# A change to a kernel

A Trainium2 kernel in Tile. Each change is traced through the code before it is run; then its result is given, and at the end why.

## The inputs

From the reference program:

~~~python
D_MODEL = 1024
BATCH = 1
SEQ = 1024
DEPTH = 1
CHUNK = 64
EPS = 1e-6
N_MOD = 6
D_HGRN = 512
D_S5 = 256
D_LRU = 256
D_MIX = D_HGRN + D_S5 + D_LRU
HGRN_HEADS = 4
HGRN_DK = D_HGRN // HGRN_HEADS
S5_GROUP = 16
S5_GROUPS = D_S5 // S5_GROUP
S5_STATE = 64
S5_DT_MIN = 0.001
S5_DT_MAX = 0.1
LRU_BLOCKS = 4
LRU_BLOCK = D_LRU // LRU_BLOCKS
CONV_W = 4
LRU_C = 8.0
PEER_HEADS = 8
N_KEYS = 128
N_EXPERTS = N_KEYS * N_KEYS
PEER_DQ = 256
PEER_TOPK = 16
PEER_BLOCK = 128
IN_COLS = 4 * D_HGRN + D_S5 + 2 * D_LRU
IN_SPLITS = (D_HGRN, 2 * D_HGRN, 3 * D_HGRN, 4 * D_HGRN, 4 * D_HGRN + D_S5, 4 * D_HGRN + D_S5 + D_LRU)
kernel_name = 'hybrid_hgrn2_s5_rglru_peer_adaln'
~~~

The reference program's inputs, by name, type and shape:

~~~text
x: float32 [1, 1024, 1024]
c: float32 [1, 1024]
w_mod: float32 [1, 1024, 6144]
b_mod: float32 [1, 6144]
g_mix: float32 [1, 1024]
w_in: float32 [1, 1024, 2816]
hgrn_lb_logits: float32 [1, 512]
s5_a_re: float32 [1, 16, 64]
s5_a_im: float32 [1, 16, 64]
s5_b_re: float32 [1, 16, 64, 16]
s5_b_im: float32 [1, 16, 64, 16]
s5_c_re: float32 [1, 16, 16, 64]
s5_c_im: float32 [1, 16, 16, 64]
s5_log_dt: float32 [1, 16]
s5_d: float32 [1, 256]
s5_w_glu: float32 [1, 256, 256]
s5_b_glu: float32 [1, 256]
lru_conv_w: float32 [1, 4, 256]
lru_conv_b: float32 [1, 256]
lru_w_a: float32 [1, 4, 64, 64]
lru_b_a: float32 [1, 256]
lru_w_x: float32 [1, 4, 64, 64]
lru_b_x: float32 [1, 256]
lru_lambda: float32 [1, 256]
g_branch: float32 [1, 1024]
w_out: float32 [1, 1024, 1024]
g_ffn: float32 [1, 1024]
peer_w_q: float32 [1, 1024, 2048]
peer_sub_keys: float32 [1, 2, 128, 128]
peer_u: float32 [1, 16384, 1024]
peer_v: float32 [1, 16384, 1024]
g_final: float32 [1024]
~~~

## The kernel

This version passes the check below. Parts that the changes do not touch are left out, as marked.

~~~python
from contextlib import ExitStack
from itertools import chain
import math
import concourse.bass as bass
import concourse.tile as tile
from concourse import mybir
from concourse._compat import with_exitstack
from concourse.masks import make_identity
F32 = mybir.dt.float32
I32 = mybir.dt.int32
U32 = mybir.dt.uint32
U8 = mybir.dt.uint8
F32R = mybir.dt.float32r
AF = mybir.ActivationFunctionType
OP = mybir.AluOpType
AX = mybir.AxisListType
SEQ = 1024
DM = 1024
KT = DM // 128
EPS = 1e-6
BLOCKS = [1, 2, 2, 2, 1]
NTILE = SEQ // 128
DSET = [1, 2, 3, 4]
ND = len(DSET) * 128
TBM = 256
GT = 16
GA = 8
AGB = 3
SB = 4
OB = 2
GK = 2
PS = 3
PH = 1
PW = 2
DEFER = ()
LM = 1
S5G = (1, 3, 5, 7)
RTG = (1, 3, 5, 7)
GM = 2
GB = 0
UP = (0, 1)
UPN = 3
SG = 4
WB = 6
NQ = 4
UHB = 4
UB = 3
WPB = 3
MV = (0,0)
GT2 = 1
RF = 4
RB = 5
EB = 3
PLAN = [("F", 0), ("P", 0, None), ("F", 1), ("F", 2), ("G", 2), ("F", 3), ("G", 2), ("F", 4), ("P", None, 0), ("P", 5, None),
        ("D",), ("P", 6, 5), ("P", 7, 6), ("P", None, 7), ("E",)]
NH = 4
HP = 8
TOPK = 16
NS = HP * TOPK
NK = 128
CANDS = [(a, TOPK // (a + 1)) for a in range(TOPK)]
NCAND = sum(n for _, n in CANDS)
SEG8 = [((0, 8, 1), 0), ((8, 4, 1), 16), ((12, 2, 1), 24), ((14, 2, 1), 29), ((16, 1, 1), 33), ((17, 3, 2), 36)]
NC8 = 20
NEG = -3.0e38
COL_Q, COL_F, COL_I, COL_G, COL_U, COL_X, COL_Z = 0, 512, 1024, 1536, 2048, 2304, 2560
VECS = [("c", 8), ("b_mod", 48), ("g_mix", 8), ("g_branch", 8), ("g_ffn", 8), ("hgrn_lb_logits", 4),
# ... lines 68 to 70 left out
def trunk(ctx, tc, x, c, w_mod, b_mod, g_mix, w_in, hgrn_lb_logits, s5_a_re, s5_a_im, s5_b_re, s5_b_im,
# ... lines 72 to 75 left out
    V, S, G, P_, D = nc.vector, nc.scalar, nc.gpsimd, nc.tensor, nc.sync
    src = {"c": c, "b_mod": b_mod, "g_mix": g_mix, "g_branch": g_branch, "g_ffn": g_ffn,
           "hgrn_lb_logits": hgrn_lb_logits, "s5_d": s5_d, "s5_b_glu": s5_b_glu, "lru_conv_b": lru_conv_b,
           "lru_b_a": lru_b_a, "lru_b_x": lru_b_x, "lru_lambda": lru_lambda, "lru_conv_w": lru_conv_w,
           "s5_a_re": s5_a_re, "s5_a_im": s5_a_im}
    x, w_mod, w_in, w_out, w_q = x[0], w_mod[0], w_in[0], w_out[0], peer_w_q[0]
    u_tab, v_tab, out = peer_u[0], peer_v[0], out[0]
    keep = ctx.enter_context(tc.tile_pool(name="keep", bufs=1))
    pk_ = ctx.enter_context(tc.tile_pool(name="pk", bufs=2))
    rp = ctx.enter_context(tc.tile_pool(name="rp", bufs=RF))
    rctx, fctx = ExitStack(), ExitStack()
    rows_, turn = [rp] * RF, [0]
    sm = rctx.enter_context(tc.tile_pool(name="sm", bufs=2))
    ps = fctx.enter_context(tc.tile_pool(name="ps", bufs=PS, space=bass.MemoryType.PSUM))
    pg_ = fctx.enter_context(tc.tile_pool(name="pg", bufs=GK, space=bass.MemoryType.PSUM))
    ph = fctx.enter_context(tc.tile_pool(name="ph", bufs=PH, space=bass.MemoryType.PSUM))
    pw = fctx.enter_context(tc.tile_pool(name="pw", bufs=PW, space=bass.MemoryType.PSUM))
    const = fctx.enter_context(tc.tile_pool(name="const", bufs=1))
    wp = fctx.enter_context(tc.tile_pool(name="wp", bufs=WPB))
    hp_ = fctx.enter_context(tc.tile_pool(name="hp", bufs=2))
    pp = fctx.enter_context(tc.tile_pool(name="pp", bufs=1))
    t2 = fctx.enter_context(tc.tile_pool(name="t2", bufs=2))
    gp = fctx.enter_context(tc.tile_pool(name="gp", bufs=1))
    sfp = fctx.enter_context(tc.tile_pool(name="sf", bufs=2))
    def bank():
        return ps.tile([128, 512], F32, name="bank")
    def T4():
        return t2.tile([128, 1024], F32, name="s5", bufs=SB)
    def T2():
        return t2.tile([128, 512], F32, name="t2")
    def TS():
        return T4()[:, 0:512]
    def CS():
        return t2.tile([128, 2, TBM], F32, name="lr", bufs=4).rearrange("p a t -> p (a t)")
    def tile_n(pool, name, shape, n, **kw):
        return pool.tile([128] + shape[:-1] + [TBM], F32, name=name, **kw)[(slice(None),) * len(shape) + (slice(0, n),)]
    def mm(o, l, r, st, sp):
        P_.matmul(o, l, r, start=st, stop=sp)
    ident = keep.tile([128, 128], F32, name="ident")
    make_identity(nc, ident)
    ones = const.tile([128, 128], F32, name="ones")
    V.memset(ones, 1.0)
    epsc = keep.tile([128, 1], F32, name="epsc")
    V.memset(epsc, EPS)
    iof = keep.tile([128, 128], F32, name="iof")
    G.iota(iof, [[1, 128]], base=0, channel_multiplier=0, allow_small_or_imprecise_dtypes=True)
    rows = TS()[:, 0:128]
    V.memset(rows, 0.0)
    col = {}
    r0 = 0
    for nm, n in VECS:
# ... lines 127 to 129 left out
        elif nm in ("s5_a_re", "s5_a_im"):
            ap = ap[0].rearrange("(k two) s -> k (two s)", two=2)
        else:
            ap = ap.rearrange("o (k p) -> (o k) p", p=128)
        S.dma_start(out=rows[r0:r0 + n], in_=ap)
        col[nm] = r0
        r0 += n
    cols = const.tile([128, 128], F32, name="cols")
    b0 = bank()
    P_.transpose(b0[:, 0:128], rows, ident)
    V.tensor_copy(cols, b0[:, 0:128])
    def cv(nm, i=0, n=None):
        a = col[nm] + i
        return cols[:, a:a + (1 if n is None else n)]
    cond = const.tile([128, KT], F32, name="cond")
    S.activation(cond, cv("c", 0, 8), AF.Silu)
    mod = const.tile([128, 48], F32, name="mod")
    def load_w(w, c0):
        t = wp.tile([128, KT, 128], F32, name="w")
        D.dma_start(out=t, in_=w[:, c0:c0 + 128].rearrange("(k p) n -> p k n", p=128))
        return t
    def load_w2(w, k0, c0):
        t = wp.tile([128, 2, 512], F32, name="w")
        D.dma_start(out=t, in_=w[k0 * 128:(k0 + 2) * 128, c0:c0 + 512].rearrange("(k p) n -> p k n", p=128))
        return t
# ... lines 155 to 157 left out
        for k0 in range(0, KT, 2):
# ... lines 159 to 171 left out
    def mod_cols(a):
        pm = mod_rows(a, MV[0] if a < 16 else MV[1])
        for i in range(4):
            jk = TS()[:, 0:128]
            V.scalar_tensor_tensor(jk, pm[:, i * 128:i * 128 + 128], 1.0, ident, op0=OP.mult, op1=OP.mult,
                                   accum_out=mod[:, a + i:a + i + 1])
        V.tensor_tensor(mod[:, a:a + 4], mod[:, a:a + 4], cv("b_mod", a, 4), OP.add)
    gmod = const.tile([128, KT], F32, name="gmod")
    def load_x(t, q=D):
        xt = T4()
        q.dma_start(out=xt, in_=x[t * 128:(t + 1) * 128])
        return xt
    def rstd_rows(ss, n, p=""):
        sm_ = pk_ if p else sfp
        r = sm_.tile([128, 1], F32, name=p + "rs")
        S.activation(r, ss, AF.Sqrt, bias=epsc, scale=1.0 / n)
        r2 = sm_.tile([128, 1], F32, name=p + "rs2")
        V.reciprocal(r2, r)
        return r2
    def rstd_newton(ss, n):
        nw = pk_.tile([128, 3], F32, name="nw")
        a, y, t = [nw[:, i:i + 1] for i in range(3)]
        V.tensor_scalar(a, ss, 1.0 / n, EPS, op0=OP.mult, op1=OP.add)
        V.tensor_single_scalar(t.bitcast(I32), a.bitcast(I32), 1, OP.arith_shift_right)
        V.tensor_scalar(y.bitcast(I32), t.bitcast(I32), -1.0, float(0x5F3759DF), op0=OP.mult, op1=OP.add)
        for _ in range(4):
            V.scalar_tensor_tensor(t, y, a, y, op0=OP.mult, op1=OP.mult)
            V.tensor_scalar(t, t, -0.5, 1.5, op0=OP.mult, op1=OP.add)
            V.tensor_tensor(y, y, t, OP.mult)
        return y
    def sumsq(xt, scr, p=""):
        ss = (pk_ if p else sfp).tile([128, 1], F32, name=p + "ss")
        S.activation(scr, xt, AF.Square, accum_out=ss)
        return ss
    lbt = const.tile([128, 4, 4], F32, name="lbt")
# ... lines 207 to 211 left out
    lb = const.tile([128, 4], F32, name="lb")
    V.tensor_tensor(lb, lbt[:, 3], lbt[:, 3], OP.subtract)
    lb1 = const.tile([128, 4], F32, name="lb1")
    V.tensor_scalar(lb1, lb, -1.0, 1.0, op0=OP.mult, op1=OP.add)
    state = const.tile([128, NH, 128], F32, name="state")
    V.memset(state, 0.0)
    s5s = const.tile([128, 2, 8], F32, name="s5s")
    V.memset(s5s, 0.0)
    xc_tail = const.tile([128, 2, 3], F32, name="xc_tail")
    V.memset(xc_tail, 0.0)
    lru_h = const.tile([128, 2], F32, name="lru_h")
# ... lines 223 to 228 left out
    gff = const.tile([128, KT], F32, name="gff")
    def bc_row(nm, a):
        t = (keep if nm == "gt2" else const).tile([128, DM], F32, name=nm)
        for half in range(2):
            hs = slice(half * 512, half * 512 + 512)
            c0 = a * 128 + half * 512
            br = T2()
            D.dma_start(out=br, in_=b_mod[:, c0:c0 + 512].to_broadcast([128, 512]))
            V.tensor_tensor(t[:, hs], mod_rows(a + 4 * half, MV[1]), br, OP.add)
            yield
        bcast[nm] = t
    def late_mod():
        yield from bc_row("gt1", 16)
        for a in (24, 28, 32, 36):
            mod_cols(a)
            yield
        V.scalar_tensor_tensor(gff, mod[:, 32:40], 1.0, cv("g_ffn", 0, 8), op0=OP.add, op1=OP.mult)
    def branch_norm(y, ks, n):
        TB = y[0].shape[-1]
        sq = [None] * len(ks)
        pb = bank()
        for i, k in enumerate(ks):
            s_ = TS()[:, 0:TB]
            S.activation(s_, y[k], AF.Square)
            mm(pb[:, 0:TB], ones, s_, i == 0, i == len(ks) - 1)
        r = TS()[:, 0:TB]
        S.activation(r, pb[:, 0:TB], AF.Sqrt, bias=epsc, scale=1.0 / n)
        V.reciprocal(r, r)
        for k in ks:
            V.scalar_tensor_tensor(y[k], y[k], cv("g_branch", k), r, op0=OP.mult, op1=OP.mult)
    def norm_x(xt):
        xn = T4()
        r = rstd_rows(sumsq(xt, xn), DM)
        S.activation(xn, xt, AF.Copy, scale=r)
        return xn
    def norm_T(xn, hT, j, sc_, sh_):
        for half in range(2):
            bk = bank()
            for k in range(4):
                kk = 4 * half + k
                P_.transpose(bk[:, k * 128:k * 128 + 128], xn[:, kk * 128:kk * 128 + 128], ident)
            for k in range(4):
                kk = 4 * half + k
                S.activation(hT[:, kk, j * 128:j * 128 + 128], bk[:, k * 128:k * 128 + 128], AF.Identity,
                             bias=sh_[:, kk:kk + 1], scale=sc_[:, kk:kk + 1])
    later, side = [], []
    def front(t0, NT):
        TB = 128 * NT
        hT = tile_n(hp_, "hT", [KT, TB], TB)
        for j in range(NT):
            xn = norm_x(load_x(t0 + j, S if t0 == 0 else D))
            yield
            norm_T(xn, hT, j, gmod, mod[:, 0:8])
        yield
        steps = [0]
        def proj(c0):
            w = load_w(w_in, c0)
            bk = bank()
            for k in range(KT):
                mm(bk[:, 0:TB], w[:, k], hT[:, k], k == 0, k == KT - 1)
            return bk[:, 0:TB]
        f = tile_n(pp, "f", [NH, TB], TB)
        q = tile_n(pp, "q", [NH, TB], TB)
        kk_ = tile_n(pp, "kk_", [NH, TB], TB)
        v = pp.tile([128, TBM // 128, 512], F32, name="v")
        u = tile_n(pp, "u", [2, TB], TB)
        xc = pp.tile([128, 2, TBM + 3], F32, name="xc")[:, :, 0:TB + 3]
        zg = tile_n(pp, "zg", [2, TB], TB)
        for h in range(NH):
            S.activation(f[:, h], proj(COL_F + 128 * h), AF.Sigmoid)
        for h in range(NH):
            S.activation(f[:, h], f[:, h], AF.Identity, bias=lb[:, h:h + 1], scale=lb1[:, h:h + 1])
        S.activation(kk_, f, AF.Identity, bias=ones[:, 0:1], scale=-1.0)
        for h in range(NH):
            S.activation(q[:, h], proj(COL_Q + 128 * h), AF.Silu)
        vb = [bank() for _ in range(NT)]
        for k0 in range(0, KT, 2):
            w = load_w2(w_in, k0, COL_I)
            for j in range(NT):
                for k in range(2):
                    mm(vb[j], hT[:, k0 + k, j * 128:j * 128 + 128], w[:, k], k0 + k == 0, k0 + k == KT - 1)
        for j in range(NT):
            S.copy(v[:, j], vb[j])
        V.tensor_copy(xc[:, :, 0:3], xc_tail)
        for i in range(2):
            S.copy(u[:, i], proj(COL_U + 128 * i))
        for i in range(2):
            S.copy(xc[:, i, 3:], proj(COL_X + 128 * i))
        V.tensor_copy(xc_tail, xc[:, :, TB:TB + 3])
        for i in range(2):
            S.activation(zg[:, i], proj(COL_Z + 128 * i), AF.Gelu_apprx_tanh)
        yield
        E_ = G if t0 in S5G else V
        def s5_parts():
            ys = tile_n(t2, "ys", [2, TB], TB, bufs=1)
            for cc in range(NT):
                cs_ = slice(cc * 128, cc * 128 + 128)
                for qg in range(2):
                    yield
                    kq = slice(4 * qg, 4 * qg + 4)
                    w = T4().rearrange("p (r k t) -> p r k t", r=2, k=4)
                    x_ = T4().rearrange("p (r k t) -> p r k t", r=2, k=4)
                    pb = [bank().rearrange("p (k t) -> p k t", k=4) for _ in range(2)]
                    for j in range(4):
                        for ri in range(2):
                            mm(pb[ri][:, j], bT[:, ri, 4 * qg + j], u[:, qg, cs_], True, True)
                    rc = rotc[:, kq].unsqueeze(1).to_broadcast([128, 2, 4, 128])
                    rs = rots[:, kq].unsqueeze(1).to_broadcast([128, 2, 4, 128])
                    for ri in range(2):
                        V.tensor_tensor(x_[:, ri], pb[ri], rots[:, kq], OP.mult)
                        V.tensor_tensor(w[:, ri], pb[ri], rotc[:, kq], OP.mult)
                    V.tensor_tensor(w[:, 0], w[:, 0], x_[:, 1], OP.add)
                    V.tensor_tensor(w[:, 1], w[:, 1], x_[:, 0], OP.subtract)
                    V.tensor_tensor(w[:, :, :, 0], w[:, :, :, 0], s5s[:, :, kq], OP.add)
                    dk_ = dec[:, kq].rearrange("p k t -> p (k t)")
                    for ri in range(2):
                        wf = w[:, ri].rearrange("p k t -> p (k t)")
                        V.tensor_tensor_scan(wf, dk_, wf, 0.0, OP.mult, OP.add)
                    E_.tensor_tensor(x_, w, rc, OP.mult)
                    E_.tensor_tensor(w, w, rs, OP.mult)
                    V.tensor_tensor(s5s[:, 0, kq], x_[:, 0, :, 127], w[:, 1, :, 127], OP.subtract)
                    V.tensor_tensor(s5s[:, 1, kq], x_[:, 1, :, 127], w[:, 0, :, 127], OP.add)
                    V.tensor_tensor(s5s[:, :, kq], s5s[:, :, kq], mag[:, kq].unsqueeze(1).to_broadcast([128, 2, 4]), OP.mult)
                    py = bank()
                    for j in range(4):
                        js = slice(32 * j, 32 * j + 32)
                        mm(py[js, 0:128], cT[:, 0, qg, js], x_[:, 0, j], True, False)
                        mm(py[js, 0:128], cT[:, 1, qg, js], x_[:, 1, j], False, False)
                        mm(py[js, 0:128], cT[:, 2, qg, js], w[:, 1, j], False, False)
                        mm(py[js, 0:128], cT[:, 1, qg, js], w[:, 0, j], False, True)
                    V.scalar_tensor_tensor(ys[:, qg, cs_], u[:, qg, cs_], cv("s5_d", qg), py[:, 0:128],
                                           op0=OP.mult, op1=OP.add)
            yield
            S.activation(ys, ys, AF.Gelu_apprx_tanh)
            for qo in range(2):
                pg = bank()
                for qi in range(2):
                    mm(pg[:, 0:TB], wglu[:, qi, qo * 128:qo * 128 + 128], ys[:, qi], qi == 0, qi == 1)
                S.activation(u[:, qo], pg[:, 0:TB], AF.Sigmoid, bias=cv("s5_b_glu", qo))
            V.tensor_tensor(u, u, ys, OP.mult)
        def lru_parts():
            xv = tile_n(t2, "lr", [2, TB], TB, bufs=4)
            ga = tile_n(t2, "lr", [2, TB], TB, bufs=4)
            gi = tile_n(t2, "lr", [2, TB], TB, bufs=4)
            aw = tile_n(t2, "lr", [2, TB], TB, bufs=4)
            for i in range(2):
                V.tensor_scalar(xv[:, i], xc[:, i, 0:TB], cv("lru_conv_w", i), cv("lru_conv_b", i),
                                op0=OP.mult, op1=OP.add)
                for w in range(1, 4):
                    V.scalar_tensor_tensor(xv[:, i], xc[:, i, w:w + TB], cv("lru_conv_w", 2 * w + i), xv[:, i],
                                           op0=OP.mult, op1=OP.add)
            yield
            for i in range(2):
                pg = bank()
                mm(pg[:, 0:TB], bd[:, i], xv[:, i], True, True)
                mm(pg[:, TB:2 * TB], bd[:, 2 + i], xv[:, i], True, True)
                S.activation(ga[:, i], pg[:, 0:TB], AF.Sigmoid, bias=cv("lru_b_a", i))
                S.activation(gi[:, i], pg[:, TB:2 * TB], AF.Sigmoid, bias=cv("lru_b_x", i))
            for i in range(2):
                S.activation(aw[:, i], ga[:, i], AF.Tanh, scale=spp[:, i:i + 1])
                S.activation(ga[:, i], ga[:, i], AF.Exp, scale=spn[:, i:i + 1])
            yield
            V.tensor_tensor(gi, gi, xv, OP.mult)
            S.activation(xv, ga, AF.Square)
            V.scalar_tensor_tensor(aw, xv, 1.0, aw, op0=OP.add, op1=OP.mult)
            S.activation(aw, aw, AF.Sqrt)
            V.tensor_tensor(gi, gi, aw, OP.mult)
            for i in range(2):
                V.tensor_tensor_scan(xv[:, i], ga[:, i], gi[:, i], lru_h[:, i:i + 1], OP.mult, OP.add)
                V.tensor_copy(lru_h[:, i:i + 1], xv[:, i, TB - 1:TB])
            V.tensor_tensor(zg, xv, zg, OP.mult)
            yield
        yh = f
        cks = [slice(cc * 128, cc * 128 + 128) for cc in range(NT)]
        scT = []
        for cc in range(NT):
            sc_ = t2.tile([128, NH, 128], F32, name="scT", bufs=2)
            G.memset(sc_, 0.0)
            scT.append(sc_)
        def level(m):
            for _ in range(2 if t0 else LM):
                if side and steps[0] < 16:
                    next(side[0], None)
                    steps[0] += 1
            for cc in range(NT):
                pk = ph.tile([128, NH, 128], F32, name="pk")
                for h in range(NH):
                    mm(pk[:, h], kk_[:, h, cks[cc]], q[:, h, cks[cc]], True, True)
                V.copy_predicated(scT[cc], masks[:, m].unsqueeze(1).to_broadcast([128, NH, 128]), pk)
        parts = chain(lru_parts(), s5_parts())
        level(0)
        next(parts, None)
        V.tensor_tensor(q, q, f, OP.mult)
        pr = f
        for m in range(7):
            level(m + 1)
            next(parts, None)
            bs = 1 << m
            n = TB // (2 * bs)
            qv = q.rearrange("p h (n e b) -> p h n e b", e=2, b=bs)[:, :, :, 1]
            kv = kk_.rearrange("p h (n e b) -> p h n e b", e=2, b=bs)[:, :, :, 0]
            prv = pr.rearrange("p h (n e) -> p h n e", e=2)
            prn = sfp.tile([128, NH, TBM // (2 * bs)], F32, name=f"pr{m}", bufs=1)[:, :, 0:n]
            if bs == 1:
                qv, kv = qv[:, :, :, 0], kv[:, :, :, 0]
                V.tensor_tensor(qv, qv, prv[:, :, :, 0], OP.mult)
                V.tensor_tensor(kv, kv, prv[:, :, :, 1], OP.mult)
            else:
                V.tensor_tensor(qv, qv, prv[:, :, :, 0].unsqueeze(3).to_broadcast([128, NH, n, bs]), OP.mult)
                V.tensor_tensor(kv, kv, prv[:, :, :, 1].unsqueeze(3).to_broadcast([128, NH, n, bs]), OP.mult)
            V.tensor_tensor(prn, prv[:, :, :, 0], prv[:, :, :, 1], OP.mult)
            pr = prn
        for cc in range(NT):
            cs_ = cks[cc]
            po = bank()
            for h in range(NH):
                hs = slice(h * 128, h * 128 + 128)
                mm(po[:, hs], v[:, cc, hs], scT[cc][:, h], True, False)
                mm(po[:, hs], state[:, h], q[:, h, cs_], False, True)
            pt = bank()
            for h in range(NH):
                P_.transpose(pt[:, h * 128:h * 128 + 128], kk_[:, h, cs_], ident)
            kt = T2()
            S.copy(kt, pt)
            pst = bank()
            for h in range(NH):
                hs = slice(h * 128, h * 128 + 128)
                mm(pst[:, hs], kt[:, hs], v[:, cc, hs], True, True)
            for h in range(NH):
                V.scalar_tensor_tensor(state[:, h], state[:, h], pr[:, h, cc:cc + 1], pst[:, h * 128:h * 128 + 128],
                                       op0=OP.mult, op1=OP.add)
            sq = T2()
            S.activation(sq, po, AF.Square)
            o_ = T2()
            S.copy(o_, po)
            pn = bank()
            mm(pn, ones, sq, True, True)
            rn = T2()
            S.activation(rn, pn, AF.Sqrt, bias=epsc, scale=1.0 / 128)
# ... lines 468 to 470 left out
        for _ in parts:
# ... lines 472 to 494 left out
        h2T = tile_n(hp_, "hT", [KT, TB], TB)
# ... lines 496 to 511 left out
    def product_keys(t0, NT, h2T):
        TB = 128 * NT
        vals = [sm.tile([128, 16, TOPK], F32, name="vals", bufs=2) for _ in range(NT)]
        inds = [sm.tile([128, 16, TOPK], U32, name="inds", bufs=2) for _ in range(NT)]
        E_ = G if t0 in RTG else V
        rs = [(sm.tile([128, HP, TOPK], F32, name="best"), sm.tile([128, HP, TOPK], F32, name="ef")) for _ in range(NT)]
        eids = [None if t0 + j in DSET else pk_.tile([128, HP * TOPK], I32, name="eid", bufs=EB) for j in range(NT)]
        for hpi in range(2 * HP):
            w = load_w(w_q, hpi * 128)
            bk = pw.tile([128, 512], F32, name="wq")
# ... lines 522 to 524 left out
            qT = t2.tile([128, TBM], F32, name="qT", bufs=2)[:, 0:TB]
# ... lines 526 to 528 left out
            sc = t2.tile([128, TBM], F32, name="sc", bufs=2)[:, 0:TB]
# ... lines 530 to 542 left out
        for j in range(NT):
            res.append(route(rs[j], eids[j], DSET.index(t0 + j) if t0 + j in DSET else None))
            if t0 + j in DSET:
                later.append((DSET.index(t0 + j), res[-1][0]))
        for j in range(NT):
            toks[t0 + j] = (t0 + j, None, *res[j])
    def top16(vo, io, s_, n):
        rest = sm.tile([128, n], F32, name=f"rest{n}")
        V.max(vo[:, 0:8], s_)
        V.max_index(io[:, 0:8], vo[:, 0:8], s_)
        V.match_replace(rest, vo[:, 0:8], s_, NEG)
        V.max(vo[:, 8:16], rest)
        V.max_index(io[:, 8:16], vo[:, 8:16], rest)
    def route_part(vals, inds, E_, r, h0):
        hs, HH = slice(h0, h0 + 4), 4
        vv = vals[:, 2 * h0:2 * h0 + 8].rearrange("p (h e) k -> p h e k", e=2)
        fi = sm.tile([128, 8, TOPK], F32, name="fi", bufs=2)
# ... lines 560 to 562 left out
        cand = sm.tile([128, HH, NCAND], F32, name="cand", bufs=2)
        cidx = sm.tile([128, HH, NCAND], F32, name="cidx", bufs=2)
        o = 0
        for a, n in CANDS:
            if n > 1:
                for dst, s_ in ((cand, vv), (cidx, fv)):
                    V.tensor_tensor(dst[:, :, o:o + n], s_[:, :, 1, 0:n],
                                    s_[:, :, 0, a:a + 1].to_broadcast([128, HH, n]), OP.add)
                o += n
        m = NCAND - o
        for dst, s_ in ((cand, vv), (cidx, fv)):
            V.tensor_tensor(dst[:, :, o:], s_[:, :, 0, TOPK - m:], s_[:, :, 1, 0:1].to_broadcast([128, HH, m]), OP.add)
        cid8 = sm.tile([128, HH, NC8], F32, name="cid8", bufs=2)
        for (o, n, d), p0 in SEG8:
            G.tensor_copy(cid8[:, :, o:o + n], cidx[:, :, p0:p0 + (n - 1) * d + 1:d])
        best, ef = r
        pos = sm.tile([128, HH, TOPK], U32, name="pos", bufs=2)
        for h in range(HH):
            top16(best[:, h0 + h], pos[:, h], cand[:, h], NCAND)
        pf = sm.tile([128, HH, TOPK], F32, name="pf", bufs=2)
        V.tensor_copy(pf, pos)
        if E_ is V:
            for h in range(HH):
                for k in range(TOPK):
                    io, ci, n = (io8, cid8, NC8) if k < 8 else (io50, cidx, NCAND)
                    jk = sm.tile([128, NCAND], F32, name="jk")
                    V.scalar_tensor_tensor(jk[:, 0:n], io, pf[:, h, k:k + 1], ci[:, h], op0=OP.is_equal, op1=OP.mult,
                                           accum_out=ef[:, h0 + h, k:k + 1])
            return
        for k0, hn, io, ci, n in ((0, 4, io8, cid8, NC8), (8, 2, io50, cidx, NCAND)):
            for h in range(0, HH, hn):
                sh = [128, hn, 8, n]
                oh = sm.tile([128, 2 * 8 * NCAND], F32, name="oh", bufs=1)[:, 0:hn * 8 * n]
                oh = oh.rearrange("p (h k c) -> p h k c", h=hn, k=8)
                V.tensor_tensor(oh, io.unsqueeze(1).unsqueeze(1).to_broadcast(sh),
                                pf[:, h:h + hn, k0:k0 + 8].unsqueeze(3).to_broadcast(sh), OP.is_equal)
                E_.tensor_tensor(oh, oh, ci[:, h:h + hn].unsqueeze(2).to_broadcast(sh), OP.mult)
                V.tensor_reduce(ef[:, h0 + h:h0 + h + hn, k0:k0 + 8], oh, AX.X, OP.add)
    def route(r, eid, j):
        dense = j is not None
        best, ef = r
        if dense:
            sc4 = sm.tile([128, 2 * 8 * NCAND], F32, name="oh", bufs=1)
# ... lines 606 to 610 left out
        else:
            gate = pk_.tile([128, HP, TOPK], F32, name="gate", bufs=EB)
        V.tensor_tensor(gate, best, best[:, :, 0:1].to_broadcast([128, HP, TOPK]), OP.subtract)
        S.activation(gate, gate, AF.Exp)
        gs = sm.tile([128, HP], F32, name="gs")
# ... lines 616 to 623 left out
        bk = pw.tile([128, 512], F32, name="wq").rearrange("p (a s) -> p a s", a=4)
# ... lines 625 to 627 left out
        tT = gp.tile([128, 4, NS], F32, name="tT", bufs=len(DSET))
        S.copy(tT[:, 0:3], bk[:, 0:3])
        S.activation(tT[:, 3], bk[:, 2], AF.Copy, scale=-1.0)
        return tT, None
    class Tok:
        pass
    def u_start(t, h2, eid, gate):
        o = Tok()
        o.t, o.h2, o.eid, o.gate = t, h2, eid, gate
        o.act = pk_.tile([128, NS], F32, name="act", bufs=3)
        if t not in DSET:
            o.h2 = pk_.tile([128, DM], F32, name="h2", bufs=1)
            S.dma_start(out=o.h2, in_=h2r[t * 128:(t + 1) * 128])
        return o
    def gates(j, tT):
        for c in range(128 // GT):
            stg = gp.tile([128, NK, GT], F32, name="stg", bufs=1)
            for q in range(GT // 4):
                pg = pg_.tile([128, 4, 128], F32, name="gk")
                t4 = slice(c * GT + q * 4, c * GT + q * 4 + 4)
                oh = gp.tile([128, 2, 4, 128], F32, name="oh2", bufs=OB)
# ... lines 649 to 663 left out
    def dense():
        fctx.close()
        rctx.close()
        dv = ctx.enter_context(tc.tile_pool(name="dv", bufs=2))
        if RB > RF:
            rq = ctx.enter_context(tc.tile_pool(name="rq", bufs=RB - RF))
            rows_.extend([rq] * (RB - RF))
        nt = len(DSET)
        dk = ctx.enter_context(tc.tile_pool(name="dk", bufs=1))
        dp = ctx.enter_context(tc.tile_pool(name="dp", bufs=2))
        dps = ctx.enter_context(tc.tile_pool(name="dps", bufs=2, space=bass.MemoryType.PSUM))
        acc = dk.tile([128, nt, DM], F32, name="acc")
        QW = DM // NQ
        hh = dk.tile([128, KT, ND], F32R, name="hh")
        hl = dk.tile([128, KT, ND], F32R, name="hl")
        for k in range(KT):
            hr = dp.tile([128, ND], F32, name="ag", bufs=AGB)
# ... lines 681 to 684 left out
        for g in range(NK):
            rs_ = slice(g * 128, g * 128 + 128)
            un = dp.tile([128, DM], F32, name="un", bufs=UB)
            D.dma_start(out=un, in_=u_tab[rs_])
            if g % GA == 0:
                gt = dp.tile([128, ND // GT, GA, GT], F32, name="gt")
                D.dma_start(out=gt, in_=gd[:, :, g:g + GA].rearrange("c p a t -> p c a t"))
            us = []
            for half in range(2):
                uh = dp.tile([128, 4, 128], F32R, name="uh", bufs=UHB)
                ul = dp.tile([128, 4, 128], F32R, name="ul", bufs=UHB)
                us.append((uh, ul))
                bk = dps.tile([128, 4, 128], F32, name="T")
# ... lines 698 to 702 left out
            pA = dps.tile([128, 512], F32, name="A")[:, 0:ND]
# ... lines 704 to 708 left out
            ag = dp.tile([128, ND], F32, name="ag", bufs=AGB)
# ... lines 710 to 712 left out
            w = dp.tile([128, 2, ND], F32R, name="w", bufs=WB)
# ... lines 714 to 719 left out
            for qd in range(NQ):
                qs = slice(qd * QW, qd * QW + QW)
                vn = dv.tile([128, SG, QW], F32, name="vn", bufs=UB)
                D.dma_start(out=vn, in_=v_tab[g0 * 128:(g + 1) * 128, qs].rearrange("(e p) d -> p e d", p=128))
                vh = dv.tile([128, SG, QW], F32R, name="vh")
                S.copy(vh, vn)
                vl = dv.tile([128, SG, QW], F32R, name="vl")
                G.tensor_tensor(vl, vn, vh.bitcast(F32), OP.subtract)
                for j0 in range(0, nt, 2):
                    pv = dps.tile([128, 2, QW], F32, name="V", bufs=4)
                    for j in range(2):
                        js = slice((j0 + j) * 128, (j0 + j) * 128 + 128)
                        for e in range(SG):
                            mm(pv[:, j], ws[e][:, 0, js], vh[:, e], e == 0, False)
                            mm(pv[:, j], ws[e][:, 0, js], vl[:, e], False, False)
                            mm(pv[:, j], ws[e][:, 1, js], vh[:, e], False, e == SG - 1)
                    a = acc[:, j0:j0 + 2, qs]
                    if g0 == 0:
                        V.tensor_copy(a, pv)
                    else:
                        V.tensor_tensor(a, a, pv, OP.add)
            ws = []
        dense.end = acc, dp, dv
    def dense_end():
        acc, dp, dv = dense.end
        QW = DM // NQ
        for j in range(len(DSET)):
            tmp = dp.tile([128, DM], F32, name="un", bufs=UB)
            V.tensor_tensor(tmp, acc[:, j], bcast["gt2"], OP.mult)
            finish(DSET[j], tmp, lambda: dv.tile([128, DM], F32, name="vn", bufs=UB))
    def row():
        turn[0] += 1
        return rows_[turn[0] % len(rows_)].tile([128, DM], F32, name="row")
    def u_slot(o, k):
        ur = row()
        G.indirect_dma_start(out=ur, out_offset=None, in_=u_tab,
                             in_offset=bass.IndirectOffsetOnAxis(ap=o.eid[:, k:k + 1], axis=0))
        if o.t in UP and k % UPN == 1:
            G.tensor_tensor(ur, ur, o.h2, OP.mult)
            S.activation(ur, ur, AF.Copy, accum_out=o.act[:, k:k + 1])
        else:
            V.scalar_tensor_tensor(ur, ur, 1.0, o.h2, op0=OP.mult, op1=OP.mult, accum_out=o.act[:, k:k + 1])
    def v_start(o):
        o.wgt = pk_.tile([128, NS], F32, name="wgt")
        S.activation(o.wgt, o.act, AF.Gelu_apprx_tanh)
        V.tensor_tensor(o.wgt, o.wgt, o.gate.rearrange("p h k -> p (h k)"), OP.mult)
        o.fin = pk_.tile([128, DM], F32, name="fin", bufs=1)
    def v_slot(o, k):
        vr = row()
        G.indirect_dma_start(out=vr, out_offset=None, in_=v_tab,
                             in_offset=bass.IndirectOffsetOnAxis(ap=o.eid[:, k:k + 1], axis=0))
        if k == 0:
            V.tensor_scalar(o.fin, vr, o.wgt[:, k:k + 1], None, op0=OP.mult)
        else:
            V.scalar_tensor_tensor(o.fin, vr, o.wgt[:, k:k + 1], o.fin, op0=OP.mult, op1=OP.add)
    def v_end(o):
        t, tmp = o.t, o.fin
        V.tensor_tensor(tmp, tmp, bcast["gt2"], OP.mult)
        finish(t, tmp, row)
    def finish(t, tmp, row):
        xt, gfin = row(), row()
        S.dma_start(out=gfin, in_=g_final.rearrange("(o d) -> o d", o=1).to_broadcast([128, DM]))
        S.dma_start(out=xt, in_=x1d[t * 128:(t + 1) * 128])
        V.tensor_tensor(tmp, tmp, xt, OP.add)
        r = rstd_newton(sumsq(tmp, xt, "f"), DM)
        V.scalar_tensor_tensor(tmp, tmp, r, gfin, op0=OP.mult, op1=OP.mult)
        S.dma_start(out=out[t * 128:(t + 1) * 128], in_=tmp)
# ... lines 787 to 791 left out
    def drain(side):
        for g in side:
            for _ in g:
                pass
        side.clear()
    def run_front(b):
        t0, n = blocks[b]
        if b == 0:
            side.append(late_mod())
        for h2T in front(t0, n) if b else head:
            pass
        drain(side)
# ... lines 804 to 830 left out
    G.iota(it_, [[1, 128]], base=0, channel_multiplier=0)
    is_ = CS()[:, 0:128].bitcast(I32)
    G.iota(is_, [[0, 128]], base=0, channel_multiplier=1)
# ... lines 834 to 840 left out
    V.scalar_tensor_tensor(xm, xf, 1.0, sf, op0=OP.add, op1=OP.mult)
    masks = const.tile([128, 8, 128], U8, name="masks")
# ... lines 843 to 848 left out
    bd = const.tile([128, 4, 128], F32, name="bd")
# ... lines 850 to 854 left out
    sp = const.tile([128, 8, 2], F32, name="sp")
    lam = cv("lru_lambda", 0, 2)
    S.activation(sp[:, 0], lam, AF.Abs)
    S.activation(sp[:, 1], sp[:, 0], AF.Exp, scale=-1.0)
    V.tensor_scalar(sp[:, 2], sp[:, 1], 1.0, None, op0=OP.add)
    S.activation(sp[:, 3], sp[:, 2], AF.Ln)
# ... lines 861 to 869 left out
    spp = const.tile([128, 2], F32, name="spp")
    spn = const.tile([128, 2], F32, name="spn")
    V.tensor_scalar(spp, sp[:, 7], 8.0, None, op0=OP.mult)
    V.tensor_scalar(spn, sp[:, 7], -8.0, None, op0=OP.mult)
    CW = [6.28125, 0.0019350051879882812, 3.0199159819567e-07]
    MAGIC = 12582912.0
    PI = 3.1415925
    def reduce_angle(a, n, tmp):
        V.tensor_scalar(tmp, a, 1.0 / (2.0 * math.pi), MAGIC, op0=OP.mult, op1=OP.add)
        V.tensor_scalar(tmp, tmp, MAGIC, None, op0=OP.subtract)
        for k in CW:
            V.scalar_tensor_tensor(a, tmp, -k, a, op0=OP.mult, op1=OP.add)
        V.tensor_scalar(a, a, PI, -PI, op0=OP.min, op1=OP.max)
    halfpi = const.tile([128, 1], F32, name="halfpi")
    V.memset(halfpi, math.pi / 2)
    def sincos(s_out, c_out, a, tmp):
        S.activation(s_out, a, AF.Sin)
        S.activation(tmp, a, AF.Abs)
        S.activation(c_out, tmp, AF.Sin, bias=halfpi, scale=-1.0)
    ld = const.tile([8, 2], F32, name="ld")
    S.dma_start(out=ld, in_=s5_log_dt.rearrange("o (k two) -> (o k) two", two=2))
    ldx = CS()[0:8, 0:128].rearrange("p (a b) -> p a b", a=2)
    V.tensor_copy(ldx, ld.unsqueeze(2).to_broadcast([8, 2, 64]))
    b1 = bank()
    P_.transpose(b1[:, 0:8], ldx.rearrange("k a b -> k (a b)"), ident[0:8, 0:8])
    z5 = const.tile([128, 16, 8], F32, name="z5")
    dtc, lre, lim, mag, th, sn, cs, tq, abr, abi, den, nr, zr_, zi_, ta, tb_ = [z5[:, i] for i in range(16)]
    S.activation(dtc, b1[:, 0:8], AF.Exp)
    V.tensor_single_scalar(lre, cv("s5_a_re", 0, 8), -1e-4, OP.min)
    V.tensor_copy(lim, cv("s5_a_im", 0, 8))
# ... lines 900 to 910 left out
    V.tensor_scalar(nr, abr, 1.0, None, op0=OP.subtract)
# ... lines 912 to 920 left out
    bre, bim = bw[:, 0], bw[:, 1]
    for t, a in ((bre, s5_b_re), (bim, s5_b_im)):
        S.dma_start(out=t, in_=a[0].rearrange("(k two) s c -> (two s) k c", two=2))
    bT = const.tile([128, 2, 8, 128], F32, name="bT")
    G.memset(bT, 0.0)
    zrb = zr_.unsqueeze(2).to_broadcast([128, 8, 16])
    zib = zi_.unsqueeze(2).to_broadcast([128, 8, 16])
    for ri in range(2):
        t1, t2_ = bw[:, 2], bw[:, 3]
        V.tensor_tensor(t1, bre if ri == 0 else bim, zrb, OP.mult)
        V.tensor_tensor(t2_, bim if ri == 0 else bre, zib, OP.mult)
        bx = CS()[:, 0:256].rearrange("p (k e c) -> p k e c", e=2, c=16)
        V.memset(bx, 0.0)
        for e in range(2):
            pr = slice(64 * e, 64 * e + 64)
            V.tensor_tensor(bx[pr, :, e, :], t1[pr], t2_[pr], OP.subtract if ri == 0 else OP.add)
        bxf = bx.rearrange("p k e c -> p (k e c)")
        bb = bank()
        for q in range(2):
            P_.transpose(bb[:, q * 128:q * 128 + 128], bxf[:, q * 128:q * 128 + 128], ident)
        for k in range(8):
            pr = slice(32 * (k % 4), 32 * (k % 4) + 32)
            V.tensor_copy(bT[pr, ri, k], bb[pr, (k // 4) * 128:(k // 4) * 128 + 128])
    par = const.tile([128, 2], F32, name="par")
    pi = CS()[:, 0:2].bitcast(I32)
    G.iota(pi[:, 0:1], [[0, 1]], base=0, channel_multiplier=1)
# ... lines 947 to 950 left out
    cT = const.tile([128, 3, 2, 128], F32, name="cT")
    for ri, a in ((0, s5_c_re), (1, s5_c_im)):
        cx = CS()[:, 0:256].rearrange("p (q e s) -> p q e s", q=2, e=2)
        cr = CS()[:, 0:128].rearrange("p (q s) -> p q s", q=2)
        S.dma_start(out=cr, in_=a[0].rearrange("(q g) c s -> (g c) q s", q=2))
        for e in range(2):
            V.tensor_scalar(cx[:, :, e], cr, par[:, e:e + 1], None, op0=OP.mult)
        bb = bank()
        for q in range(2):
            P_.transpose(bb[:, q * 128:q * 128 + 128], cx[:, q].rearrange("p e s -> p (e s)"), ident)
        V.tensor_scalar(cT[:, ri], bb[:, 0:256].rearrange("p (q s) -> p q s", q=2),
                        1.0 if ri == 0 else -1.0, None, op0=OP.mult)
        if ri == 0:
            V.tensor_scalar(cT[:, 2], cT[:, 0], -1.0, None, op0=OP.mult)
    dec = const.tile([128, 8, 128], F32, name="dec")
    V.tensor_copy(dec, mag.unsqueeze(2).to_broadcast([128, 8, 128]))
    V.memset(dec[:, :, 0:1], 0.0)
    tau = CS()[:, 0:128]
    G.iota(tau, [[1, 128]], base=1, channel_multiplier=0, allow_small_or_imprecise_dtypes=True)
    rotc = const.tile([128, 8, 128], F32, name="rotc")
    rots = const.tile([128, 8, 128], F32, name="rots")
    for half in range(2):
# ... lines 973 to 976 left out
        reduce_angle(angf, 512, atf)
        kq = slice(4 * half, 4 * half + 4)
        sincos(rots[:, kq].rearrange("p k t -> p (k t)"), rotc[:, kq].rearrange("p k t -> p (k t)"), angf, atf)
    wglu = const.tile([128, 2, 256], F32, name="wglu")
    S.dma_start(out=wglu, in_=s5_w_glu[0].rearrange("(k p) n -> p k n", p=128))
    skT = const.tile([128, 2, 128], F32, name="skT")
    sk = CS()[:, 0:256].rearrange("p (a d) -> p a d", a=2)
    S.dma_start(out=sk, in_=peer_sub_keys[0].rearrange("a k d -> k a d"))
    bb = bank()
    for a in range(2):
        P_.transpose(bb[:, a * 128:a * 128 + 128], sk[:, a], ident)
    V.tensor_copy(skT, bb[:, 0:256].rearrange("p (a d) -> p a d", a=2))
    io8 = sm.tile([128, NC8], F32, name="io8", bufs=1)
    for (o, n, d), p0 in SEG8:
        G.iota(io8[:, o:o + n], [[d, n]], base=p0, channel_multiplier=0, allow_small_or_imprecise_dtypes=True)
    io50 = sm.tile([128, NCAND], F32, name="io50", bufs=1)
    G.iota(io50, [[1, NCAND]], base=0, channel_multiplier=0, allow_small_or_imprecise_dtypes=True)
    next(head)
    for step in PLAN:
        if step[0] == "F":
# ... lines 997 to 1002 left out
        elif step[0] == "E":
            dense_end()
        else:
            phase(step[1], step[2])
_INS = ['x', 'c', 'w_mod', 'b_mod', 'g_mix', 'w_in', 'hgrn_lb_logits', 's5_a_re', 's5_a_im', 's5_b_re', 's5_b_im',
# ... lines 1008 to 1010 left out
_OUTS = [((1, 1024, 1024), 'float32')]
def kernel(**inputs):
# ... lines 1013 to 1019 left out
    for name in _INS:
        a = _np.ascontiguousarray(inputs[name])
        arrays[f"in_{name}_dram"] = a
        args.append(nc.dram_tensor(f"in_{name}_dram", a.shape, _mybir.dt.from_np(a.dtype), kind="ExternalInput").ap())
    for i, (shape, dtype) in enumerate(_OUTS):
        dt = _mybir.dt.from_np(_np.dtype(dtype))
        args.append(nc.dram_tensor(f"out_{i}_dram", shape, dt, kind="ExternalOutput").ap())
    with _tile.TileContext(nc, schedule_with_timeline_sim=True) as tc:
        trunk(tc, *args)
    r = _run(nc, [arrays], core_ids=[0])
    got = tuple(r.results[0][f"out_{i}_dram"] for i in range(len(_OUTS)))
    return got[0]
~~~

## The check

Each version is built for the chip and then run in the instruction-level simulator with its race detector on. The run must end, and the outputs must be finite and agree with the reference within bounds. A version can fail by a data race, a semaphore race, a deadlock, NaN or inf, wrong values, a read of memory that it has not written, or a refusal by the build. The simulator fills memory that was never written with NaN and refuses most reads of bytes that still belong to an earlier tile. Tile gives a tile its slot at its first write; tiles of one tag take their slots in the order in which the code first writes them, while other ready work may be reordered; a deadlock over slots is found when the kernel is built. The race detector takes semaphore waits and drains, with what follows from them, as order. Queue order serves between TensorE's matmuls and transposes, except in the row-tile case below; on another engine it does not order a compute instruction's write after an earlier compute instruction's read, whatever the distance. It also counts as data races, when nothing orders them, two engines on one PSUM bank and 32-partition quadrant, reads included; two matmuls from different row tiles of one tiling mode into one bank and quadrant; and two Pool instructions in which different Q7 cores both read or both write the same 16 partitions, the cores being counted from each operand's start partition. A wait on an engine's compute instruction covers its earlier compute instructions. Most reads of SBUF or PSUM bytes last written under another tensor's name are refused, padding included.

## Change 1, to the kernel above

~~~diff
--- before.py
+++ after.py
@@ -35,7 +35,7 @@
 DEFER = ()
 LM = 1
 S5G = (1, 3, 5, 7)
-RTG = (1, 3, 5, 7)
+RTG = (1, 3, 5)
 GM = 2
 GB = 0
 UP = (0, 1)
@@ -46,8 +46,10 @@
 UHB = 4
 UB = 3
 WPB = 3
-MV = (0,0)
+MV = (2, 0)
 GT2 = 1
+PORD = -1
+PSTEP = 1
 RF = 4
 RB = 5
 EB = 3
@@ -294,29 +296,6 @@
         u = tile_n(pp, "u", [2, TB], TB)
         xc = pp.tile([128, 2, TBM + 3], F32, name="xc")[:, :, 0:TB + 3]
         zg = tile_n(pp, "zg", [2, TB], TB)
-        for h in range(NH):
-            S.activation(f[:, h], proj(COL_F + 128 * h), AF.Sigmoid)
-        for h in range(NH):
-            S.activation(f[:, h], f[:, h], AF.Identity, bias=lb[:, h:h + 1], scale=lb1[:, h:h + 1])
-        S.activation(kk_, f, AF.Identity, bias=ones[:, 0:1], scale=-1.0)
-        for h in range(NH):
-            S.activation(q[:, h], proj(COL_Q + 128 * h), AF.Silu)
-        vb = [bank() for _ in range(NT)]
-        for k0 in range(0, KT, 2):
-            w = load_w2(w_in, k0, COL_I)
-            for j in range(NT):
-                for k in range(2):
-                    mm(vb[j], hT[:, k0 + k, j * 128:j * 128 + 128], w[:, k], k0 + k == 0, k0 + k == KT - 1)
-        for j in range(NT):
-            S.copy(v[:, j], vb[j])
-        V.tensor_copy(xc[:, :, 0:3], xc_tail)
-        for i in range(2):
-            S.copy(u[:, i], proj(COL_U + 128 * i))
-        for i in range(2):
-            S.copy(xc[:, i, 3:], proj(COL_X + 128 * i))
-        V.tensor_copy(xc_tail, xc[:, :, TB:TB + 3])
-        for i in range(2):
-            S.activation(zg[:, i], proj(COL_Z + 128 * i), AF.Gelu_apprx_tanh)
         yield
         E_ = G if t0 in S5G else V
         def s5_parts():
@@ -328,10 +307,10 @@
                     kq = slice(4 * qg, 4 * qg + 4)
                     w = T4().rearrange("p (r k t) -> p r k t", r=2, k=4)
                     x_ = T4().rearrange("p (r k t) -> p r k t", r=2, k=4)
-                    pb = [bank().rearrange("p (k t) -> p k t", k=4) for _ in range(2)]
+                    pb = [pw.tile([128, 512], F32, name="wq").rearrange("p (k t) -> p k t", k=4) for _ in range(2)]
                     for j in range(4):
                         for ri in range(2):
-                            mm(pb[ri][:, j], bT[:, ri, 4 * qg + j], u[:, qg, cs_], True, True)
+                            mm(pb[ri][:, j], bT[32 * j:32 * j + 32, ri, qg], u[32 * j:32 * j + 32, qg, cs_], True, True)
                     rc = rotc[:, kq].unsqueeze(1).to_broadcast([128, 2, 4, 128])
                     rs = rots[:, kq].unsqueeze(1).to_broadcast([128, 2, 4, 128])
                     for ri in range(2):
@@ -398,6 +377,35 @@
                 V.tensor_copy(lru_h[:, i:i + 1], xv[:, i, TB - 1:TB])
             V.tensor_tensor(zg, xv, zg, OP.mult)
             yield
+        for i in range(2):
+            S.copy(u[:, i], proj(COL_U + 128 * i))
+        V.tensor_copy(xc[:, :, 0:3], xc_tail)
+        for i in range(2):
+            S.copy(xc[:, i, 3:], proj(COL_X + 128 * i))
+        V.tensor_copy(xc_tail, xc[:, :, TB:TB + 3])
+        for i in range(2):
+            S.activation(zg[:, i], proj(COL_Z + 128 * i), AF.Gelu_apprx_tanh)
+        parts = chain(*[p() for p in (lru_parts, s5_parts)[::PORD]])
+        for h in range(NH):
+            S.activation(f[:, h], proj(COL_F + 128 * h), AF.Sigmoid)
+            if h % PSTEP == 0:
+                next(parts, None)
+        for h in range(NH):
+            S.activation(f[:, h], f[:, h], AF.Identity, bias=lb[:, h:h + 1], scale=lb1[:, h:h + 1])
+        S.activation(kk_, f, AF.Identity, bias=ones[:, 0:1], scale=-1.0)
+        for h in range(NH):
+            S.activation(q[:, h], proj(COL_Q + 128 * h), AF.Silu)
+            if h % PSTEP == 0:
+                next(parts, None)
+        vb = [bank() for _ in range(NT)]
+        for k0 in range(0, KT, 2):
+            w = load_w2(w_in, k0, COL_I)
+            for j in range(NT):
+                for k in range(2):
+                    mm(vb[j], hT[:, k0 + k, j * 128:j * 128 + 128], w[:, k], k0 + k == 0, k0 + k == KT - 1)
+        for j in range(NT):
+            S.copy(v[:, j], vb[j])
+        next(parts, None)
         yh = f
         cks = [slice(cc * 128, cc * 128 + 128) for cc in range(NT)]
         scT = []
@@ -415,7 +423,6 @@
                 for h in range(NH):
                     mm(pk[:, h], kk_[:, h, cks[cc]], q[:, h, cks[cc]], True, True)
                 V.copy_predicated(scT[cc], masks[:, m].unsqueeze(1).to_broadcast([128, NH, 128]), pk)
-        parts = chain(lru_parts(), s5_parts())
         level(0)
         next(parts, None)
         V.tensor_tensor(q, q, f, OP.mult)
@@ -890,7 +897,7 @@
     S.dma_start(out=ld, in_=s5_log_dt.rearrange("o (k two) -> (o k) two", two=2))
     ldx = CS()[0:8, 0:128].rearrange("p (a b) -> p a b", a=2)
     V.tensor_copy(ldx, ld.unsqueeze(2).to_broadcast([8, 2, 64]))
-    b1 = bank()
+    b1 = pg_.tile([128, 4, 128], F32, name="gk").rearrange("p a s -> p (a s)")
     P_.transpose(b1[:, 0:8], ldx.rearrange("k a b -> k (a b)"), ident[0:8, 0:8])
     z5 = const.tile([128, 16, 8], F32, name="z5")
     dtc, lre, lim, mag, th, sn, cs, tq, abr, abi, den, nr, zr_, zi_, ta, tb_ = [z5[:, i] for i in range(16)]
@@ -921,8 +928,7 @@
     bre, bim = bw[:, 0], bw[:, 1]
     for t, a in ((bre, s5_b_re), (bim, s5_b_im)):
         S.dma_start(out=t, in_=a[0].rearrange("(k two) s c -> (two s) k c", two=2))
-    bT = const.tile([128, 2, 8, 128], F32, name="bT")
-    G.memset(bT, 0.0)
+    bT = const.tile([128, 2, 2, 128], F32, name="bT")
     zrb = zr_.unsqueeze(2).to_broadcast([128, 8, 16])
     zib = zi_.unsqueeze(2).to_broadcast([128, 8, 16])
     for ri in range(2):
@@ -935,12 +941,10 @@
             pr = slice(64 * e, 64 * e + 64)
             V.tensor_tensor(bx[pr, :, e, :], t1[pr], t2_[pr], OP.subtract if ri == 0 else OP.add)
         bxf = bx.rearrange("p k e c -> p (k e c)")
-        bb = bank()
+        bb = pg_.tile([128, 4, 128], F32, name="gk").rearrange("p a s -> p (a s)")
         for q in range(2):
             P_.transpose(bb[:, q * 128:q * 128 + 128], bxf[:, q * 128:q * 128 + 128], ident)
-        for k in range(8):
-            pr = slice(32 * (k % 4), 32 * (k % 4) + 32)
-            V.tensor_copy(bT[pr, ri, k], bb[pr, (k // 4) * 128:(k // 4) * 128 + 128])
+        V.tensor_copy(bT[:, ri], bb[:, 0:256].rearrange("p (q t) -> p q t", q=2))
     par = const.tile([128, 2], F32, name="par")
     pi = CS()[:, 0:2].bitcast(I32)
     G.iota(pi[:, 0:1], [[0, 1]], base=0, channel_multiplier=1)
@@ -955,7 +959,7 @@
         S.dma_start(out=cr, in_=a[0].rearrange("(q g) c s -> (g c) q s", q=2))
         for e in range(2):
             V.tensor_scalar(cx[:, :, e], cr, par[:, e:e + 1], None, op0=OP.mult)
-        bb = bank()
+        bb = pg_.tile([128, 4, 128], F32, name="gk").rearrange("p a s -> p (a s)")
         for q in range(2):
             P_.transpose(bb[:, q * 128:q * 128 + 128], cx[:, q].rearrange("p e s -> p (e s)"), ident)
         V.tensor_scalar(cT[:, ri], bb[:, 0:256].rearrange("p (q s) -> p q s", q=2),
@@ -982,7 +986,7 @@
     skT = const.tile([128, 2, 128], F32, name="skT")
     sk = CS()[:, 0:256].rearrange("p (a d) -> p a d", a=2)
     S.dma_start(out=sk, in_=peer_sub_keys[0].rearrange("a k d -> k a d"))
-    bb = bank()
+    bb = pg_.tile([128, 4, 128], F32, name="gk").rearrange("p a s -> p (a s)")
     for a in range(2):
         P_.transpose(bb[:, a * 128:a * 128 + 128], sk[:, a], ident)
     V.tensor_copy(skT, bb[:, 0:256].rearrange("p (a d) -> p a d", a=2))
~~~

### Trace

**Step 1. Inventory, in diff order.**
- `RTG` loses 7, which alters the engine that route work uses for the block with t0=7.
- `MV = (2, 0)`: the second argument of `mod_rows` becomes 2 for a < 16. `PORD = -1` and `PSTEP = 1` are new names.
- The projections leave the head of `front`. They now sit after the definitions of `s5_parts` and `lru_parts`, behind the `yield`.
- In `s5_parts`, `pb` moves from `ps`/"bank" to `pw`/"wq" (2 slots). Its matmuls become 32-row slices of `bT` and `u`.
- The new projection block goes u, xc, zg, then `parts`, then f, q and v, with `next(parts, None)` between them. The old `parts` line is removed.
- `b1` and three `bb` tiles move to `pg_`/"gk".
- `bT` shrinks to `[128, 2, 2, 128]`, its memset is removed, and one copy per ri fills it.

**Step 2. RTG and the new names.**
The block starts are 0, 1, 3, 5, 7. With t0=7, `E_ = G if t0 in RTG else V` gives V, so `route_part` takes `if E_ is V:`. That loop writes `jk` and `ef` for every h and k. Columns `k < 8` use `io8`/`cid8` and the rest use `io50`/`cidx`, all written in printed lines. t0=0 takes the same branch, since 0 was never in RTG. All operands are SBUF. The middle of `product_keys` is left out, but this line closes the selection.
`MV[0]` reaches only `mod_rows`, whose body is left out, so the effect of value 2 cannot be traced. `PORD` and `PSTEP` are module constants defined before use, and `h % 1 == 0` always holds.

**Step 3. Does the new `bT` hold the right values?**
Before, block k had rows 32*(k%4) to +32 from `bb` columns (k//4)*128 to +128, with zeros on the other rows. With k = 4*qg + j, that is rows 32j to 32j+32 and columns qg*128 to +128. Now `bT[:, ri]` is all of `bb[:, 0:256]` viewed as (q t), so `bT[32j:32j+32, ri, qg]` is the same 32×128 block. Contracting only rows 32j to 32j+31 drops products that were zero.
Every byte of `bT` is written: two copies of 256 columns fill 2*2*128 columns on 128 partitions. Removing the memset leaves nothing unwritten. Values close.

**Step 4. Operands of the new matmul.**
`mm(pb[ri][:, j], bT[32 * j:32 * j + 32, ri, qg], u[32 * j:32 * j + 32, qg, cs_], True, True)`
The stationary operand is 32×128, the moving operand 32×128, and the output 128 partitions × 128 fp32. Both operands start at partition 32j, a legal row position of 0, 32, 64 or 96. The output of 512 bytes fits a quarter of the 2 KiB bank. It is legal as a single instruction.

**Step 5. Are the four row tiles ordered into one bank?**
`pb` holds two whole banks. The first trip, qg=0 and cc=0, issues:
- j=0: rows 0-31, `pb[0]` columns 0-127; then `pb[1]` columns 0-127.
- j=1: rows 32-63, `pb[0]` columns 128-255; then `pb[1]` columns 128-255.
- j=2: rows 64-95, columns 256-383 of each.
- j=3: rows 96-127, columns 384-511 of each.

Each output spans partitions 0-127, hence all four quadrants. The tile mode is the same for all: 32 rows by 128 columns. So `pb[0]` receives writes from row tiles 0, 1, 2 and 3 in the same bank and the same quadrants.
Could something order them? Only matmuls stand between the j=0 and j=1 writes to `pb[0]`: the loop has no reader on another engine. The first V read, `V.tensor_tensor(x_[:, ri], pb[ri], rots[:, kq], OP.mult)`, follows all eight. Tile gives two TensorE instructions queue order only. The Trainium skill's PSUM page says two TensorE writes from different row tiles of one mode into one bank and quadrant raise the collision, and its TensorE page describes such matmuls as running concurrently with starts about 4 ns apart.
Could disjoint columns save it? The same page's rule is by bank and quadrant, not address, so they do not. Alternating ri does not help either, because j=0 on `pb[0]` and j=1 on `pb[0]` are two instructions apart with no wait. A wait by the j=0 matmul on `u` or `bT` is before both and orders neither against the other. The last trip (qg=1, last cc) has the same shape. The old form used all 128 rows, one row tile, where queue order serves. This suspicion stays open and reaches a fault.

**Step 6. Does `start=True` clear something needed?**
Each of the four writes clears the bank's bits, not its data, and none accumulates. Values would survive if the writes were ordered.

**Step 7. Slots of "wq" and "bank".**
`pb` takes both "wq" slots. They free after the four V reads, and no statement between needs a third "wq" from this generator. `product_keys` writes "wq" between its own steps; printed lines show no held "wq" across a `yield`. `vb` holds at most 2 of 3 "bank" slots, and no `next(parts)` falls between its first write and `S.copy(v[:, j], vb[j])`. No cycle appears.

**Step 8. Reordered generators.**
`[::PORD]` puts `s5_parts` first. Its first `next` stops at the inner `yield`; later ones read `u`, written just before `parts` is built. `lru_parts` reads `xc` and `zg`, also written earlier. Neither touches `f`, `q`, `kk_` or `v`. `V.tensor_copy(xc_tail, xc[:, :, TB:TB + 3])` follows both xc copies. The final `for _ in parts:` drains the rest. Generator calls are lazy, so no tile is written early.

**Step 9. "gk" tiles at setup.**
The shape `[128, 4, 128]` is one bank and rearranges to 512 columns. `b1[:, 0:8]` and `bb[:, 0:256]` are written by transposes before V or S reads them. The transposes into each `bb` use all 128 rows, one row tile. `b1` gets a single transpose from 8 rows. These close.

**Step 10. Weighing.**
Setup, values, slots and the reordering hold as far as printed. `mod_rows` with value 2 stays unseen. The row-tile pair in step 5 is met at the first s5 group of block 0, since nothing in the loop gives a wait that orders the two matmuls. The forecast is a data race on the PSUM bank of `pb`.

Verdict before the run: it fails with a data race (chance of passing: 5 in 100).

### Result

The version failed with a data race.

~~~text
PsumBankConflict: PSUM bank conflict (core 0): PE WRITE(wq_612) and the earlier PE WRITE(wq_612) both use PSUM bank 6, partitions 0-31, and nothing orders them: the earlier instruction is PE instruction #73 and engine PE is only synchronized with PE instructions through #59. PSUM collision: two Tensor Engine matmuls from different row tiles (stationary operands at SBUF partitions 0 and 32, tiling mode 32x128) write the same PSUM bank quadrant (partitions 0-127 and 0-127) without ordering. The PE array runs different row tiles of one tiling mode concurrently; on trn2 this is NRT error 1004 (PSUM_COLLISION) at 4 or more fp32 columns per matmul and silently wrong sums at 1-2 columns.
Prior Instruction I-614 :  PE Matmult wait:S[Activation_49]>=28 out=[dt.float32@wq_612_set:[[512, 128], [1, 128]]] in=[dt.float32@u_508_set:[[512, 32], [1, 128]], dt.float32@bT_401_set:[[512, 32], [1, 128]]] start_tensor_calc=True stop_tensor_calc=True tile_size=(32, 128) tile_position=(0, 0) 
Current Instruction I-616 :  PE Matmult out=[dt.float32@wq_612_set+128:[[512, 128], [1, 128]]] in=[dt.float32@u_508_set+16384:[[512, 32], [1, 128]], dt.float32@bT_401_set+16384:[[512, 32], [1, 128]]] start_tensor_calc=True stop_tensor_calc=True tile_size=(32, 128) tile_position=(32, 0) 
~~~

## Trying a fix

Step 5 found it: I-614 (row tile 0) and I-616 (row tile 32) write columns 0-127 and 128-255 of wq_612, bank 6, unordered. A repair must keep one row tile per bank and order each slot's reuse; `pb` indexed by j keeps the compact `bT`.

~~~diff
--- before.py
+++ after.py
@@ -308,13 +308,14 @@
                     w = T4().rearrange("p (r k t) -> p r k t", r=2, k=4)
                     x_ = T4().rearrange("p (r k t) -> p r k t", r=2, k=4)
-                    pb = [pw.tile([128, 512], F32, name="wq").rearrange("p (k t) -> p k t", k=4) for _ in range(2)]
                     for j in range(4):
+                        pb = pw.tile([128, 512], F32, name="wq")[:, 0:256].rearrange("p (r t) -> p r t", r=2)
                         for ri in range(2):
-                            mm(pb[ri][:, j], bT[32 * j:32 * j + 32, ri, qg], u[32 * j:32 * j + 32, qg, cs_], True, True)
+                            mm(pb[:, ri], bT[32 * j:32 * j + 32, ri, qg], u[32 * j:32 * j + 32, qg, cs_], True, True)
+                        rsj = rots[:, 4 * qg + j].unsqueeze(1).to_broadcast([128, 2, 128])
+                        rcj = rotc[:, 4 * qg + j].unsqueeze(1).to_broadcast([128, 2, 128])
+                        V.tensor_tensor(x_[:, :, j], pb, rsj, OP.mult)
+                        V.tensor_tensor(w[:, :, j], pb, rcj, OP.mult)
                     rc = rotc[:, kq].unsqueeze(1).to_broadcast([128, 2, 4, 128])
                     rs = rots[:, kq].unsqueeze(1).to_broadcast([128, 2, 4, 128])
-                    for ri in range(2):
-                        V.tensor_tensor(x_[:, ri], pb[ri], rots[:, kq], OP.mult)
-                        V.tensor_tensor(w[:, ri], pb[ri], rotc[:, kq], OP.mult)
                     V.tensor_tensor(w[:, 0], w[:, 0], x_[:, 1], OP.add)
                     V.tensor_tensor(w[:, 1], w[:, 1], x_[:, 0], OP.subtract)
~~~

Each "wq" tile now receives one row tile. With two slots, j=2 takes the slot of j=0 only after the V reads, which wait for the j=0 matmuls; j=3 follows j=1 likewise. The four products cover all of `x_` and `w`. PSUM stays at eight banks, and no group holds several tiles before its first reader. The unseen `mod_rows` with value 2 and the reordered generators remain the main risk, so a pass is likely but not certain. Chance of passing: 85 in 100.

The patched version passed the check.

The run confirms that one row tile per "wq" tile, with the reuse of its slot ordered through the Vector reads, removes the race and that no second fault follows in this check. A bank may still take different row tiles in turn, as those of j=0 and j=2 do here, so a repair need not keep one row tile per bank; the patched version was not run on a chip. The patch cures the fault and keeps the compact `bT`. It gives up issuing all eight matmuls before the first Vector read: j=2 and j=3 wait for slots, and each group has eight Vector products instead of four. It is these eight, two for each j, that cover `x_` and `w`, not four as the try counts them. The printed lines show no other place to mend.

## Why change 1 failed

The deciding rule is in the message and in the Trainium skill's PSUM page: different row tiles of one tiling mode may not write one bank and quadrant without ordering, at disjoint columns either. Before the change each matmul contracted all 128 rows of the zero-padded `bT`, so there was one row tile and queue order sufficed.

A chip would meet the fault too: the page reports error 1004 at 4 or more fp32 columns, and each matmul here writes 128.

The trace in hindsight. Step 5 decided it, and the result settles its doubt over whether disjoint columns or something else orders the writes. Step 3 holds as well: the dropped products were zero, and the patched version passes with the compact `bT` and the 32-row slices. It also keeps `MV = (2, 0)`, the moved projections and the reversed generators, so what step 2 left to unseen lines of `mod_rows` brought no fault in this check. The patch takes its "wq" tiles one at a time, so its pass does not test step 7's case of two held at once.

To carry over. When a matmul's contraction is cut to row slices that fall in different row tiles of one tiling mode, such as 32-row slices at different start partitions, check whether they write one PSUM bank and quadrant, even at disjoint columns, with nothing but queue order between them, because there queue order does not serve between row tiles of one tiling mode.
